# A change to a kernel

A Trainium2 kernel in Tile. Each change is traced through the code before it is run; then its result is given, and at the end why.

## The inputs

From the reference program:

~~~python
D_MODEL = 1024
BATCH = 1
SEQ = 256
DEPTH = 1
HGRN_EXPAND = 128
HGRN_WIDTH = D_MODEL
HGRN_HEADS = HGRN_WIDTH // HGRN_EXPAND
HGRN_HEAD_V = HGRN_WIDTH // HGRN_HEADS
HGRN_CHUNK = 16
POOL_WINDOWS = (2, 4, 8, 16)
POOL_GROUPS = len(POOL_WINDOWS)
POOL_WIDTH = D_MODEL
POOL_GROUP_DIM = POOL_WIDTH // POOL_GROUPS
D_FF = 4 * D_MODEL
IN_COLS = 4 * HGRN_WIDTH + POOL_WIDTH + 2 * D_MODEL
DEEPNORM_ALPHA = (2.0 * DEPTH) ** 0.25
DEEPNORM_BETA = (8.0 * DEPTH) ** -0.25
LN_EPS = 1e-5
RMS_EPS = 1e-6
N_MEM = 256
EPS = 1e-6
NEG = -1e30
ROPE_THETA = 10000.0
MOBA_HEADS = 8
MOBA_HD = 64
MOBA_WIDTH = MOBA_HEADS * MOBA_HD
MOBA_BLOCK = 256
MOBA_TOPK = 3
Q_CHUNK = 128
GMLP_GROUPS = 8
GMLP_GD = 64
GMLP_WIDTH = GMLP_GROUPS * GMLP_GD
GMLP_CHUNK = 128
N_BRANCH = 2
IN_COLS_2 = 3 * MOBA_WIDTH + 2 * GMLP_WIDTH + N_BRANCH * D_MODEL
XA_HEADS = 4
XA_HD = 128
XA_WIDTH = XA_HEADS * XA_HD
PEER_HEADS = 8
PEER_NKEYS = 128
PEER_N = PEER_NKEYS * PEER_NKEYS
PEER_DQ = 256
def setup_inputs(seed=0):
    out = dict(first_inputs(seed))
    for name, value in second_inputs(seed + 1).items():
        if name != "x":
            out[name + "_2"] = value
    return out
def setup_inputs(seed=0):
    import zlib
    import numpy as np
    out = dict(_drawn_inputs(seed))
    spreads = {}
    factors = {'lb_logits': 3.216,
     'hgrn_norm_g': 3.805,
     'norm_mix_g_2': 4.353,
     'gmlp_norm_g_2': 6.915,
     'norm_xa_g_2': 8.0,
     'norm_mem_g_2': 8.0,
     'norm_ffn_g_2': 27.84,
     'final_g_2': 31.91}
    for name, (base, spread) in spreads.items():
        noise = np.random.default_rng([zlib.crc32(name.encode()), seed]).standard_normal(out[name].shape)
        drawn = base * np.exp(spread * noise) if base else spread * noise
        out[name] = __import__('jax').numpy.asarray(drawn.astype(out[name].dtype))
    for name, factor in factors.items():
        out[name] = (out[name] * factor).astype(out[name].dtype)
    return out
~~~

## The kernel

This version passes the check below. Parts that the changes do not touch are left out, as marked.

~~~python
import math
import concourse.bass as bass
import concourse.tile as tile
from concourse import mybir
from concourse._compat import with_exitstack
from contextlib import ExitStack
F32 = mybir.dt.float32
F32R = mybir.dt.float32r
I32 = mybir.dt.int32
U32 = mybir.dt.uint32
AF = mybir.ActivationFunctionType
OP = mybir.AluOpType
AX = mybir.AxisListType
P = 128
T = 256
D = 1024
ALPHA = 2.0 ** 0.25
# ... lines 18 to 23 left out
def kernel_body(ctx: ExitStack, tc: tile.TileContext, A: dict, out: bass.AP, dbg=None):
    nc = tc.nc
    V, S, G, PE = nc.vector, nc.scalar, nc.gpsimd, nc.tensor
    const = ctx.enter_context(tc.tile_pool(name="const", bufs=1))
    keep = ctx.enter_context(tc.tile_pool(name="keep", bufs=1))
    raw_p = ctx.enter_context(tc.tile_pool(name="raw", bufs=3))
    sm = ctx.enter_context(tc.tile_pool(name="sm", bufs=2))
    ps_n = ctx.enter_context(tc.tile_pool(name="ps_n", bufs=4, space=bass.MemoryType.PSUM))
# ... lines 32 to 37 stand in the diff
        return big.tile(list(shape), dt, tag="b", name=name)
    def t2(name, shape=(P, 512), dt=F32):
        return sm.tile(list(shape), dt, tag="t2", name=name, bufs=8)
    def bank(pool, name, shape=(P, 512)):
        return pool.tile(list(shape), F32, tag="k", name=name)
    def bn(name):
        return bank(ps_n, name)
    def bp(name, shape=(P, 2, T)):
        return bank(ps_p, name, shape)
    def bs(name, shape=(P, 4, P)):
        return bank(ps_s, name, shape)
    def f32(ap):
        return ap.bitcast(F32)
    def tok(t):
        return slice(t * P, t * P + P)
    ALL = slice(0, T)
    sides = []
    def side(gen, rate=1.0):
# ... lines 56 to 62 stand in the diff
                s[2] -= 1.0
                if next(s[0], None) is None:
                    sides.remove(s)
                    break
    def finish(*which):
        for s in which:
            if s in sides:
                for _ in s[0]:
                    pass
                sides.remove(s)
    def stream(src, n, first=2048):
        c = 0
        while c < n:
            w = min(first if c == 0 else 2048, n - c)
            raw = raw_p.tile([P, 2048], F32, tag="raw", name="raw")
            nc.sync.dma_start(raw[:, :w], src[:, c:c + w])
            for o in range(0, w, 1024):
                pc = spl_p.tile([P, 2, 1024], F32R, tag="w", name="w")
                S.activation(pc[:, 0, :], raw[:, o:o + 1024], AF.Copy)
# ... lines 82 to 88 stand in the diff
        def parts():
            r = []
            for k in range(nk):
                if cur[1] == 1024:
                    cur[0], cur[1] = next(st), 0
                r.append((cur[0], cur[1]))
                cur[1] += P
            return r
        def block(o, b, pp, ts):
            for k in range(nk):
                (hi, lo), f = pp[k]
                PE.matmul(o, hi[:, f:f + P], xh(b, k, ts), start=(k == 0), stop=False)
# ... lines 101 to 115 stand in the diff
                if cur[1] == 1024:
                    pump()
            evac(b0, 2, ps, ALL)
# ... lines 119 to 125 stand in the diff
        ps = [[bn("pn") for _ in range(nh)] for _ in range(2)]
        st = stream(src, nk * n)
        def part(t, pc, k0):
            hi, lo = pc
            for kk in range(pks):
                k = k0 + kk
                for i, (xx, ww) in enumerate(((xh, hi), (xl, hi), (xh, lo))):
                    for h in range(nh):
                        PE.matmul(ps[t][h], xx(k, t), ww[:, kk * n + h * 512:kk * n + h * 512 + 512],
                                  start=(k == 0 and i == 0), stop=(k == nk - 1 and i == 2))
        npc = nk // pks
        held = []
        for i in range(npc):
            pc = next(st)
            if i < npc - tail:
                for t in range(2):
                    part(t, pc, i * pks)
                pump()
# ... lines 144 to 149 stand in the diff
                    pump()
            evac(t, ps[t])
    def xt_of(pair):
        hi, lo = pair
        return (lambda k, t: hi[:, k, tok(t)]), (lambda k, t: lo[:, k, tok(t)])
    def split_to(hi, lo, src):
        S.activation(hi, src, AF.Copy)
        V.tensor_tensor(lo, src, f32(hi), OP.subtract)
    def sigmoid(dst, src):
        S.activation(dst, src, AF.Tanh, scale=0.5)
        V.tensor_scalar(dst, dst, 0.5, 0.5, op0=OP.mult, op1=OP.add)
    def xpair(name):
        return (keep.tile([P, 8, T], F32R, tag="xh", name=name + "h"),
                keep.tile([P, 8, T], F32R, tag="xl", name=name + "l"))
# ... lines 164 to 166 left out
    xs = xpair("x")
    for h in range(4):
        k2 = slice(h * 2, h * 2 + 2)
        nc.scalar.dma_start(xT[:, k2, :], A["xT"][:, k2, :])
    for h in range(4):
        k2 = slice(h * 2, h * 2 + 2)
        split_to(xs[0][:, k2, :], xs[1][:, k2, :], xT[:, k2, :])
    ident = const.tile([P, P], F32, name="ident")
    G.memset(ident, 1.0)
    G.affine_select(ident, ident, pattern=[[1, P]], compare_op=OP.is_equal, fill=0.0, base=0, channel_multiplier=-1)
    hg, psc, g_mix, g_xa, g_mem, g_ffn = (pvec[:, i, :] for i in range(2, 8))
    epsb = const.tile([P, 1], F32, name="epsb")
    G.memset(epsb, RMS_EPS)
    iof = const.tile([P, P], F32, name="iof")
    G.iota(iof, pattern=[[1, P]], base=0, channel_multiplier=0, allow_small_or_imprecise_dtypes=True)
    def rsqrt(src, mul, eps):
        v = sm.tile([P, 1], F32, tag="rs_v", name="rs_v")
        s = sm.tile([P, 1], I32, tag="rs_s", name="rs_s")
        y = sm.tile([P, 1], F32, tag="rs_y", name="rs_y")
        a = sm.tile([P, 1], F32, tag="rs_a", name="rs_a")
# ... lines 187 to 209 stand in the diff
            jk = t2("jk")
            S.activation(jk, z[:, i * 512:i * 512 + 512], AF.Square, accum_out=ss[:, i:i + 1])
        if w > 512:
            V.tensor_tensor(ss[:, 0:1], ss[:, 0:1], ss[:, 1:2], OP.add)
        return rsqrt(ss[:, 0:1], 1.0 / w, RMS_EPS)
    def to_t(half, t, pair, gv=None):
        hi, lo = pair
        for q in range(2):
            src = half(q)
            ps = bs("tr")
            for k in range(4):
                PE.transpose(ps[:, k, :], src[:, k * P:(k + 1) * P], ident)
            k4 = slice(q * 4, q * 4 + 4)
            if gv is None:
                fr = ps
            else:
# ... lines 226 to 238 stand in the diff
    le = const.tile([P, 2, 8], F32, name="le")
    V.tensor_tensor(lmx, pvec[:, 0, :], pvec[:, 1, :], OP.max)
    for i in range(2):
        V.tensor_tensor(le[:, i, :], pvec[:, i, :], lmx, OP.subtract)
    S.activation(le, le, AF.Exp)
    V.tensor_tensor(lmx, le[:, 0, :], le[:, 1, :], OP.add)
    V.reciprocal(lmx, lmx)
    V.tensor_tensor(lb, le[:, 0, :], lmx, OP.mult)
    V.tensor_scalar(oml, lb, -0.5, 0.5, op0=OP.mult, op1=OP.add)
    V.tensor_tensor(lb, lb, oml, OP.add)
    def h4(name):
        x = big.tile([P, 2, 4, T], F32, tag="b", name=name)
        return x[:, 0], x[:, 1]
    msk = {}
    def masks():
        for nm in ("d", 16, 32):
            m = big.tile([P, P], I32, name=f"mask{nm}", bufs=1)
            if nm == "d":
                G.memset(m, 1)
                G.affine_select(m, m, pattern=[[1, P]], compare_op=OP.is_ge, fill=0.0, base=0, channel_multiplier=-1)
                G.affine_select(m, m, pattern=[[-16, 8], [0, 16]], compare_op=OP.is_ge, fill=0.0, base=0,
                                channel_multiplier=1)
            else:
                G.memset(m, 0)
                for s in range(0, P, 2 * nm):
                    G.memset(m[s:s + nm, s + nm:s + 2 * nm], 1)
            msk[nm] = m
    masks()
    scm = big.tile([P, 4, T], F32, name="scm", bufs=1)
    G.memset(scm, 1.0)
    G.memset(scm.rearrange("p h (c s) -> p (h c) s", s=16)[:, :, 0:1], 0.0)
    onesm = big.tile([P, P], F32, name="onesm", bufs=1)
    G.memset(onesm, 1.0 / P)
# ... lines 272 to 276 left out
    cm = big.tile([P, P], F32, name="cm", bufs=1)
    G.memset(cm, 0.0)
    G.affine_select(cm, cm, pattern=[[-1, P]], compare_op=OP.is_ge, fill=NEG, base=0, channel_multiplier=1)
    hst = [None, None]
    def proj_fq(u):
        h0 = u * 4
# ... lines 283 to 299 left out
    def hgrn(u):
        h0 = u * 4
# ... lines 302 to 313 left out
        S.activation(eng, gc, AF.Exp, scale=-1.0)
# ... lines 315 to 350 left out
        for nm, kk, qq in (("d", eng, qd[16]), (16, kd[16], qd[16]), (32, kd[32], qd[32])):
# ... lines 352 to 366 left out
        ps = bs("hs")
        for h in range(4):
            PE.matmul(ps[:, h, :], x128[:, h, 0:P], x128[:, h, P:T], start=True, stop=True)
        S.activation(sx, ps, AF.Copy)
        yield 1
        for t in range(2):
            ps = bs("ho")
            for h in range(4):
                c = slice((h0 + h) * P, (h0 + h + 1) * P)
                PE.matmul(ps[:, h, :], val[:, t, c], sc[t][:, h, :], start=True, stop=(t == 0))
                if t:
                    PE.matmul(ps[:, h, :], val[:, 0, c], sx[:, h, :], start=False, stop=True)
            sq = t2("sq", (P, 4, P))
            S.activation(sq, ps, AF.Square)
            V.tensor_copy(oT[:, h0:h0 + 4, tok(t)], ps)
            yield 1
            ps = bs("hm")
            PE.matmul(ps, onesm, sq, start=True, stop=True)
            S.activation(rr[:, h0:h0 + 4, tok(t)], ps, AF.Ln, bias=epsb)
            yield 1
    def hgrn_end():
        S.activation(rr, rr, AF.Exp, scale=-0.5)
        for h in range(8):
            V.scalar_tensor_tensor(oT[:, h, :], oT[:, h, :], hg[:, h:h + 1], rr[:, h, :], op0=OP.mult, op1=OP.mult)
            if h % 4 == 3:
                yield 1
        for h in range(0, 8, 2):
            c = slice(h, h + 2)
            V.tensor_tensor(oT[:, c, :], oT[:, c, :], sgo[:, c, :], OP.mult)
            split_to(os_[0][:, c, :], os_[1][:, c, :], oT[:, c, :])
            yield 1
    def evac_v(t, ps):
        for h in range(2):
            S.activation(val[:, t, h * 512:h * 512 + 512], ps[h], AF.Copy)
    proj_fq(0)
    proj_fq(1)
# ... lines 403 to 409 stand in the diff
        g = b // 2
        src = pv
        for i in range(g + 1):
            n = 1 << i
            dst = t2("pw", (P, 2, T))
            G.tensor_copy(dst[:, :, :n], src[:, :, :n])
            G.tensor_tensor(dst[:, :, n:], src[:, :, n:], src[:, :, :T - n], OP.add)
            src = dst
        pl = t2("pl", (P, 2, T))
        V.tensor_tensor(pl[:, :, :16], src[:, :, :16], rc[:, g:g + 1, :].to_broadcast([P, 2, 16]), OP.mult)
        V.tensor_scalar(pl[:, :, 16:], src[:, :, 16:], 1.0 / WINDOWS[g], None, op0=OP.mult)
        V.tensor_tensor(pl, pl, pv, OP.subtract)
        split_to(pls[0][:, b:b + 2, :], pls[1][:, b:b + 2, :], pl)
    def evac_p(b, n, ps, ts):
        pv = t2("pv", (P, 2, T))
# ... lines 425 to 433 stand in the diff
            sigmoid(dst[:, b:b + n, ts], ps)
# ... lines 435 to 440 stand in the diff
    def evac_b(b, n, ps, ts):
        for j in range(2):
            V.scalar_tensor_tensor(sgb[:, b + j, :], ps[:, j, :], psc[:, b + j:b + j + 1], sgb[:, b + j, :],
                                   op0=OP.mult, op1=OP.mult)
    gemm_t(A["w_pool"], 8, 2, ((lambda b, k, ts: pls[0][:, (b // 2) * 2 + k, ts]),
                               (lambda b, k, ts: pls[1][:, (b // 2) * 2 + k, ts])), evac_b)
    finish(sde)
    sga = b8("sga")
    gemm_t(A["w_ga"], 8, 8, xk_of(xs), evac_sig(sga))
    ms_ = (b8("mh", dt=F32R), b8("ml", dt=F32R))
    def evac_a(b, n, ps, ts):
        m = t2("mg", (P, 2, T))
        V.tensor_tensor(m, ps, sga[:, b:b + 2, :], OP.mult)
        V.tensor_tensor(m, m, sgb[:, b:b + 2, :], OP.add)
        split_to(ms_[0][:, b:b + 2, :], ms_[1][:, b:b + 2, :], m)
    gemm_t(A["w_a"], 8, 8, xk_of(os_), evac_a)
    xn = b8("xn", (P, 2, D))
    nc.gpsimd.dma_start(xn, A["xn"])
    gb1 = b8("gb1", (P, 2, D))
    for i, nm in enumerate(("ln1_g", "ln1_b")):
        nc.gpsimd.dma_start(gb1[:, i, :], A[nm].to_broadcast([P, D]))
# ... lines 462 to 500 stand in the diff
            cs = rope[:, t, 0, None, None, :].to_broadcast([P, 8, 2, 32])
            sn = rope[:, t, 1, None, :].to_broadcast([P, 8, 32])
            a = t2("ra", (P, 8, 2, 32))
            b = t2("rb", (P, 8, 2, 32))
            V.tensor_tensor(a, p4, cs, OP.mult)
            V.tensor_tensor(b[:, :, 0, :], p4[:, :, 1, :], sn, OP.mult)
            V.tensor_tensor(b[:, :, 1, :], p4[:, :, 0, :], sn, OP.mult)
# ... lines 508 to 521 stand in the diff
    def softmax(e, n, m, scale):
        mx = sm.tile([P, n], F32, tag=f"mx{n}", name="mx")
        V.tensor_reduce(mx, e, AX.X, OP.max)
        V.tensor_tensor(e, e, mx[:, :, None].to_broadcast([P, n, m]), OP.subtract)
        S.activation(e, e, AF.Exp, scale=scale)
# ... lines 527 to 583 stand in the diff
        r = rms_scale(g, 512)
# ... lines 585 to 591 stand in the diff
            for g in range(8):
                PE.matmul(ps[(g % 2) * 64:(g % 2) * 64 + 64, g // 2, :], gvn[:, t, g * 64:g * 64 + 64], wsT[:, g, :],
                          start=True, stop=True)
            z = t2("z", (P, 4, P))
            V.tensor_tensor(z, ps, bsb, OP.add)
            V.tensor_tensor(z, z, ug[:, :, tok(t)], OP.mult)
            split_to(zs[0][:, :, tok(t)], zs[1][:, :, tok(t)], z)
            yield 1
    sdg = side(gating(), 0.3)
    sda = side(attend(), 0.8)
    sga2 = b8("sga2")
    sgb2 = b8("sgb2")
    gemm_t(A["w2_ga"], 8, 8, xk_of(h2s), evac_sig(sga2))
    gemm_t(A["w2_gb"], 8, 8, xk_of(h2s), evac_sig(sgb2))
    finish(sdg)
    m2s = (b8("m2h", dt=F32R), b8("m2l", dt=F32R))
    def evac_yb(b, n, ps, ts):
# ... lines 609 to 614 stand in the diff
        V.tensor_tensor(m, m, sgb2[:, b:b + 2, :], OP.add)
        split_to(m2s[0][:, b:b + 2, :], m2s[1][:, b:b + 2, :], m)
    gemm_t(A["moba_w"], 8, 4, xk_of(oas), evac_ya)
    h3s = xpair("h3")
    def residual(pair, gv):
        def f(t, ps):
            for h in range(2):
                c = slice(h * 512, h * 512 + 512)
# ... lines 623 to 648 stand in the diff
        for j in range(0, 4, 2):
            ps = bs("xs", (P, 2, T))
            for u in range(2):
                PE.matmul(ps[:, u, :], xq[:, j + u, tok(t)], mk[:, j + u, :], start=True, stop=True)
            S.activation(e[:, j:j + 2, :], ps, AF.Copy)
        softmax(e, 4, T, P ** -0.5)
        es.append(e)
    gemm_n(A["xa_v"], 8, 512, xt_of(mTs), evac_mv)
    for t in range(2):
        e = es[t]
        pts = []
        for s in range(2):
            ps = bs("tr")
            for h in range(4):
                PE.transpose(ps[:, h, :], e[:, h, tok(s)], ident)
            pt = t2("pt", (P, 4, P))
            S.activation(pt, ps, AF.Copy)
            pts.append(pt)
        ps = bs("xo")
        for h in range(4):
            for s in range(2):
                PE.matmul(ps[:, h, :], mvv[:, s, h * P:h * P + P], pts[s][:, h, :], start=(s == 0), stop=(s == 1))
        split_to(oxs[0][:, :, tok(t)], oxs[1][:, :, tok(t)], ps)
    h4s = xpair("h4")
    gemm_n(A["xa_o"], 4, 1024, xt_of(oxs), residual(h4s, g_ffn), tail=4)
    if dbg:
        dbg("x4", x2)
    phase.close()
    big = ctx.enter_context(tc.tile_pool(name="act", bufs=13))
    spl_p = ctx.enter_context(tc.tile_pool(name="spl2", bufs=3))
    skT = b8("skT", (P, 16, P))
    nc.gpsimd.dma_start(skT, A["subkeys"])
    sco = [b8(f"sco{t}", (P, 16, P)) for t in range(2)]
# ... lines 682 to 688 left out
    I1, I2, GH, GL = (rt[:, i, :] for i in range(4))
    done = [0]
    def routing():
        tmp = []
        for t in range(2):
# ... lines 694 to 697 left out
            cs = ra[:, 512:1152].rearrange("p (h a b) -> p h a b", a=10, b=8)
# ... lines 699 to 705 left out
        for hp in range(16):
# ... lines 707 to 711 left out
        for t in range(2):
            va, ixf, cs, tv, gf, rf, c9, js, ii, ix, tp, gr, re = tmp[t]
# ... lines 714 to 721 left out
            for h in range(8):
                top16(tv[:, h, :], tp[:, h, :], cs[:, h, :, :].rearrange("p a b -> p (a b)"))
                yield 1
# ... lines 725 to 728 left out
            V.scalar_tensor_tensor(c9, gf, 9.0, rf, op0=OP.is_equal, op1=OP.mult)
            V.tensor_scalar(js[:, 0], gf, -1.0, 0.0, op0=OP.add, op1=OP.max)
            V.tensor_tensor(js[:, 0], js[:, 0], c9, OP.add)
            V.tensor_tensor(js[:, 1], rf, c9, OP.subtract)
            V.tensor_scalar(gf, gf, 1.0, 8.0, op0=OP.is_equal, op1=OP.mult)
            V.tensor_tensor(js[:, 1], js[:, 1], gf, OP.add)
            yield 1
            V.tensor_tensor(rf, tv, tv[:, :, 0:1].to_broadcast([P, 8, 16]), OP.subtract)
            S.activation(tv, rf, AF.Exp)
            sm8 = sm.tile([P, 8], F32, tag="sm8", name="sm8")
            V.tensor_reduce(sm8, tv, AX.X, OP.add)
            V.reciprocal(sm8, sm8)
            V.tensor_tensor(ii[:, 2], tv, sm8[:, :, None].to_broadcast([P, 8, 16]), OP.mult)
            yield 1
            for w in range(2):
                eq = b8("eq", (P, 8, 16, 16))
                for q in range(2):
                    hh = slice(q * 4, q * 4 + 4)
                    V.tensor_tensor(eq[:, hh].rearrange("p h k j -> p (h k) j"),
                                    js[:, w, hh].rearrange("p h k -> p (h k)")[:, :, None].to_broadcast([P, 64, 16]),
                                    iof[:, None, 0:16].to_broadcast([P, 64, 16]), OP.is_equal)
                    yield 1
                for h in range(8):
                    V.tensor_tensor(eq[:, h], eq[:, h], ixf[:, h, w, None, :].to_broadcast([P, 16, 16]), OP.mult)
                    if h % 4 == 3:
                        yield 1
                for q in range(2):
# ... lines 756 to 761 stand in the diff
            V.tensor_copy(rt[:, 0:2, tok(t)], ps[:, 0:2, :])
            gh = sm.tile([P, P], F32R, tag="gh", name="gh", bufs=1)
            S.activation(gh, ps[:, 2, :], AF.Copy)
            V.tensor_copy(GH[:, tok(t)], f32(gh))
# ... lines 766 to 785 stand in the diff
        def evac(b, n, ps, ts):
            S.activation(act[g][:, b:b + n, :], ps, AF.Gelu_apprx_tanh)
# ... lines 788 to 813 stand in the diff
        st = stream(A["peer_up"][:, g * 8192:(g + 1) * 8192], 8192)
        for i0 in range(0, 8, 2):
            wh = t2("wh", (P, 2, T), F32R)
            wl = t2("wl", (P, 2, T), F32R)
            src = act[g][:, i0:i0 + 2, :]
            split_to(wh, wl, src)
            for j in range(2):
                hi, lo = next(st)
                beg = first and i0 == 0 and j == 0
                end = last and i0 == 6 and j == 1
                for t in range(2):
                    for n, (x, w) in enumerate(((wh, hi), (wl, hi), (wh, lo))):
                        for h in range(2):
                            PE.matmul(yps[t][h], x[:, j, tok(t)], w[:, h * 512:h * 512 + 512], start=(beg and n == 0),
# ... lines 828 to 831 left out
    finish(sdr)
    sr = side(route(0, 4), 0.6)
    for g in range(6, 13):
        down(g)
    finish(sr)
# ... lines 837 to 839 left out
    sr = side(route(4, 6), 0.6)
# ... lines 841 to 844 left out
    finish(sr)
# ... lines 846 to 860 left out
def _layout(inputs):
# ... lines 862 to 869 left out
    def tok(x):
        return np.ascontiguousarray(x.reshape(2, P, D).transpose(1, 0, 2))
# ... lines 872 to 881 left out
    for nm in ("ln1_g", "ln1_b", "ln2_g", "ln2_b"):
# ... lines 883 to 886 left out
    for i, nm in enumerate(("w_q", "w_f", "w_i", "w_o", "w_p", "w_ga", "w_gb")):
# ... lines 888 to 894 left out
    for i, nm in enumerate(("w2_q", "w2_k", "w2_v", "w2_u", "w2_gv")):
        r[nm] = (tl if nm == "w2_u" else nat)(w[:, i * 512:(i + 1) * 512])
    for i, nm in enumerate(("w2_ga", "w2_gb")):
# ... lines 898 to 933 left out
~~~

## The check

Each version is built for the chip and then run in the instruction-level simulator with its race detector on. The run must end, and the outputs must be finite and agree with the reference within bounds. A version can fail by a data race, a semaphore race, a deadlock, NaN or inf, wrong values, a read of memory that it has not written, or a refusal by the build. The simulator fills memory that was never written with NaN and refuses most reads of bytes that still belong to an earlier tile. Tile gives a tile its slot at its first write; tiles of one tag take their slots in the order in which the code first writes them, while other ready work may be reordered; a deadlock over slots is found when the kernel is built.

## Change 1, to the kernel above

~~~diff
--- before.py
+++ after.py
@@ -32,6 +32,7 @@
     ps_p = ctx.enter_context(tc.tile_pool(name="ps_p", bufs=2, space=bass.MemoryType.PSUM))
     ps_s = ctx.enter_context(tc.tile_pool(name="ps_s", bufs=2, space=bass.MemoryType.PSUM))
     phase = ctx.enter_context(ExitStack())
+    ctx.enter_context(tc.manual_schedule(engines={mybir.EngineType.PE}))
     big = phase.enter_context(tc.tile_pool(name="big", bufs=10))
     spl_p = phase.enter_context(tc.tile_pool(name="spl", bufs=6))
     def b8(name, shape=(P, 8, T), dt=F32):
@@ -56,7 +57,15 @@
         s = [gen, rate, 0.0]
         sides.append(s)
         return s
+    deferred = []
+    def later(fn, n=1):
+        deferred.append([n, fn])
     def pump():
+        for d in list(deferred):
+            d[0] -= 1
+            if d[0] <= 0:
+                deferred.remove(d)
+                d[1]()
         for s in list(sides):
             s[2] += s[1]
             while s[2] >= 1.0:
@@ -82,7 +91,7 @@
                 V.tensor_tensor(pc[:, 1, :], raw[:, o:o + 1024], f32(pc[:, 0, :]), OP.subtract)
                 yield pc[:, 0, :], pc[:, 1, :]
             c += w
-    def gemm_t(src, nblk, nk, xs, evac, head=0, first=2048):
+    def gemm_t(src, nblk, nk, xs, evac, head=0, first=2048, pre=None):
         xh, xl = xs
         st = stream(src, nblk * nk * P, first)
         cur = [None, 1024]
@@ -101,15 +110,17 @@
                 PE.matmul(o, hi[:, f:f + P], xl(b, k, ts), start=False, stop=False)
                 PE.matmul(o, lo[:, f:f + P], xh(b, k, ts), start=False, stop=(k == nk - 1))
         if head:
-            hp = [parts() for _ in range(4)]
+            hp = [parts() for _ in range(head)]
             for t in range(2):
-                ps = bp("pth", (P, 4, P))
-                for b in range(4):
+                if pre:
+                    pre(t)
+                ps = bp("pth", (P, head, P))
+                for b in range(head):
                     block(ps[:, b, :], b, hp[b], tok(t))
                     if b % 2:
                         pump()
-                evac(0, 4, ps, tok(t))
-        for b0 in range(4 if head else 0, nblk, 2):
+                evac(0, head, ps, tok(t))
+        for b0 in range(head, nblk, 2):
             ps = bp("pt")
             for j in range(2):
                 block(ps[:, j, :], b0 + j, parts(), ALL)
@@ -119,7 +130,7 @@
     def xk_of(pair):
         hi, lo = pair
         return (lambda b, k, ts: hi[:, k, ts]), (lambda b, k, ts: lo[:, k, ts])
-    def gemm_n(src, nk, n, xs, evac, tail=2):
+    def gemm_n(src, nk, n, xs, evac, tail=2, pre=None):
         xh, xl = xs
         nh = n // 512
         pks = 1024 // n
@@ -144,6 +155,8 @@
             else:
                 held.append((pc, i * pks))
         for t in range(2):
+            if pre:
+                pre(t)
             for i, (pc, k0) in enumerate(held):
                 part(t, pc, k0)
                 if i % 2:
@@ -187,23 +200,25 @@
         V.tensor_scalar(v, src, mul, eps, op0=OP.mult, op1=OP.add)
         V.tensor_scalar(s, v.bitcast(I32), 1, None, op0=OP.logical_shift_right)
         V.tensor_scalar(y.bitcast(I32), s, -1.0, float(0x5F3759DF), op0=OP.mult, op1=OP.add)
+        c = 1.0
         for _ in range(3):
             V.scalar_tensor_tensor(a, y, y, v, op0=OP.mult, op1=OP.mult)
-            V.tensor_scalar(a, a, -0.5, 1.5, op0=OP.mult, op1=OP.add)
-            V.tensor_tensor(y, y, a, OP.mult)
+            V.scalar_tensor_tensor(y, a, -3.0 * c * c, y, op0=OP.add, op1=OP.mult)
+            c = -2.0 * c ** 3
+        V.tensor_scalar(y, y, 1.0 / c, None, op0=OP.mult)
         return y
-    def layer_norm(z, gb, dst):
+    def add_norm(x, ps, gb, dst):
         st = sm.tile([P, 2, 6], F32, tag="bst", name="bst")
         mv = sm.tile([P, 2], F32, tag="bmv", name="bmv")
-        for i in range(2):
-            V.bn_stats(st[:, i, :], z[:, i * 512:i * 512 + 512])
+        cs = [slice(h * 512, h * 512 + 512) for h in range(2)]
+        for h, c in enumerate(cs):
+            V.scalar_tensor_tensor(x[:, c], x[:, c], ALPHA, ps[h], op0=OP.mult, op1=OP.add)
+            V.bn_stats(st[:, h, :], x[:, c])
         V.bn_aggr(mv, st)
         r = rsqrt(mv[:, 1:2], 1.0, LN_EPS)
-        for h in range(2):
-            c = slice(h * 512, h * 512 + 512)
-            V.tensor_scalar(dst[:, c], z[:, c], mv[:, 0:1], r, op0=OP.subtract, op1=OP.mult)
-            V.tensor_tensor(dst[:, c], dst[:, c], gb[:, 0, c], OP.mult)
-            V.tensor_tensor(dst[:, c], dst[:, c], gb[:, 1, c], OP.add)
+        for c in cs:
+            V.scalar_tensor_tensor(dst[:, c], x[:, c], mv[:, 0:1], gb[:, 0, c], op0=OP.subtract, op1=OP.mult)
+            V.scalar_tensor_tensor(dst[:, c], dst[:, c], r, gb[:, 1, c], op0=OP.mult, op1=OP.add)
     def rms_scale(z, w=1024):
         ss = sm.tile([P, 2], F32, tag="ss", name="ss")
         for i in range(w // 512):
@@ -226,13 +241,15 @@
                 fr = t2("trs", (P, 4, P))
                 V.tensor_tensor(fr, ps, gv[:, k4, None].to_broadcast([P, 4, P]), OP.mult)
             split_to(hi[:, k4, tok(t)], lo[:, k4, tok(t)], fr)
+    pend = [None, None]
+    def go(t):
+        pend[t]()
     def norm_t(src, t, pair, gv):
         r = rms_scale(src)
-        def half(q):
-            h = t2("nrm")
-            V.tensor_scalar(h, src[:, q * 512:q * 512 + 512], r, None, op0=OP.mult)
-            return h
-        to_t(half, t, pair, gv)
+        hq = [t2("nrm") for _ in range(2)]
+        for q in range(2):
+            V.tensor_scalar(hq[q], src[:, q * 512:q * 512 + 512], r, None, op0=OP.mult)
+        pend[t] = lambda: to_t(lambda q: hq[q], t, pair, gv)
     lb = const.tile([P, 8], F32, name="lb")
     oml = const.tile([P, 8], F32, name="oml")
     lmx = const.tile([P, 8], F32, name="lmx")
@@ -403,7 +420,7 @@
     val = b8("val", (P, 2, D))
     oT = b8("oT")
     rr = b8("rr")
-    sd0 = side(hgrn(0))
+    sd0 = side(hgrn(0), 1.3)
     gemm_n(A["w_i"], 8, 1024, xt_of(xs), evac_v)
     pls = (b8("plh", dt=F32R), b8("pll", dt=F32R))
     def pool_side(b, pv):
@@ -425,9 +442,8 @@
         V.tensor_copy(pv, ps)
         pool_side(b, pv)
     finish(sd0)
-    sd1 = side(hgrn(1))
+    sd1 = side(hgrn(1), 1.3)
     gemm_t(A["w_p"], 8, 8, xk_of(xs), evac_p)
-    finish(sd1)
     sgo = b8("sgo")
     def evac_sig(dst):
         def f(b, n, ps, ts):
@@ -435,6 +451,7 @@
         return f
     gemm_t(A["w_o"], 8, 8, xk_of(xs), evac_sig(sgo))
     os_ = (b8("oh", dt=F32R), b8("ol", dt=F32R))
+    finish(sd1)
     sde = side(hgrn_end())
     sgb = b8("sgb")
     gemm_t(A["w_gb"], 8, 8, xk_of(xs), evac_sig(sgb))
@@ -462,39 +479,38 @@
     x1 = b8("x1", (P, 2, D))
     x1s = xpair("x1")
     def evac_mix(t, ps):
-        for h in range(2):
-            c = slice(h * 512, h * 512 + 512)
-            V.scalar_tensor_tensor(xn[:, t, c], xn[:, t, c], ALPHA, ps[h], op0=OP.mult, op1=OP.add)
-        layer_norm(xn[:, t, :], gb1, x1[:, t, :])
-        to_t(lambda q: x1[:, t, q * 512:q * 512 + 512], t, x1s)
+        add_norm(xn[:, t, :], ps, gb1, x1[:, t, :])
+        pend[t] = lambda: to_t(lambda q: x1[:, t, q * 512:q * 512 + 512], t, x1s)
     gemm_n(A["w_out"], 8, 1024, xt_of(ms_), evac_mix, tail=4)
     hs = [(b8(f"f{i}h", dt=F32R), b8(f"f{i}l", dt=F32R)) for i in range(4)]
     def evac_up(b, n, ps, ts):
-        r = t2("r", (P, n, 512 // n))
+        r = t2("r", (P, n, ts.stop - ts.start))
         S.activation(r, ps, AF.Relu)
         V.tensor_tensor(r, r, r, OP.mult)
         hi, lo = (x[:, b % 8:b % 8 + n, ts] for x in hs[b // 8])
         split_to(hi, lo, r)
-    gemm_t(A["w_up"], 32, 8, xk_of(x1s), evac_up, head=4)
+    gemm_t(A["w_up"], 32, 8, xk_of(x1s), evac_up, head=4, pre=go)
     gb2 = b8("gb2", (P, 2, D))
     for i, nm in enumerate(("ln2_g", "ln2_b")):
         nc.gpsimd.dma_start(gb2[:, i, :], A[nm].to_broadcast([P, D]))
     x2 = keep.tile([P, 2, D], F32, name="x2")
     h2s = xpair("h2")
     def evac_down(t, ps):
-        for h in range(2):
-            c = slice(h * 512, h * 512 + 512)
-            V.scalar_tensor_tensor(x1[:, t, c], x1[:, t, c], ALPHA, ps[h], op0=OP.mult, op1=OP.add)
-        layer_norm(x1[:, t, :], gb2, x2[:, t, :])
+        add_norm(x1[:, t, :], ps, gb2, x2[:, t, :])
         norm_t(x2[:, t, :], t, h2s, g_mix)
     gemm_n(A["w_down"], 32, 1024,
            ((lambda k, t: hs[k // 8][0][:, k % 8, tok(t)]),
             (lambda k, t: hs[k // 8][1][:, k % 8, tok(t)])), evac_down, tail=4)
     if dbg:
         dbg("x2", x2)
-    rope = b8("rope", (P, 2, 2, 32))
+    def two(name, dt=F32):
+        x = b8(name, (P, 2, 1024), dt)
+        return x[:, 0, :], x[:, 1, :]
+    ug, rope = two("ug")
+    ug = ug.rearrange("p (k t) -> p k t", t=T)
+    rope = rope[:, 0:128].rearrange("p (t two d) -> p t two d", two=2, d=32)
     nc.gpsimd.dma_start(rope, A["rope"])
-    qk = [b8(f"qk{i}", (P, 4, T)) for i in range(2)]
+    qk = [x.rearrange("p (k t) -> p k t", t=T) for x in two("qk")]
     def evac_qk(i):
         def f(t, ps):
             p4 = ps[0].rearrange("p (h two d) -> p h two d", two=2, d=32)
@@ -508,14 +524,16 @@
             V.tensor_tensor(a[:, :, 0, :], a[:, :, 0, :], b[:, :, 0, :], OP.subtract)
             V.tensor_tensor(a[:, :, 1, :], a[:, :, 1, :], b[:, :, 1, :], OP.add)
             af = a.rearrange("p h two d -> p (h two d)")
-            pt = bs("tr")
-            for k in range(4):
-                PE.transpose(pt[:, k, :], af[:, k * P:k * P + P], ident)
-            S.activation(qk[i][:, :, tok(t)], pt, AF.Copy)
+            def turn():
+                pt = bs("tr")
+                for k in range(4):
+                    PE.transpose(pt[:, k, :], af[:, k * P:k * P + P], ident)
+                S.activation(qk[i][:, :, tok(t)], pt, AF.Copy)
+            later(turn, 2)
         return f
     for i, nm in enumerate(("w2_q", "w2_k")):
-        gemm_n(A[nm], 8, 512, xt_of(h2s), evac_qk(i), tail=4 if i == 0 else 2)
-    av = b8("av", (P, 2, 512))
+        gemm_n(A[nm], 8, 512, xt_of(h2s), evac_qk(i), tail=4 if i == 0 else 2, pre=None if i else go)
+    av, gvn = (x.rearrange("p (t n) -> p t n", n=512) for x in two("av"))
     def evac_av(t, ps):
         S.activation(av[:, t, :], ps[0], AF.Copy)
     gemm_n(A["w2_v"], 8, 512, xt_of(h2s), evac_av)
@@ -527,57 +545,74 @@
         V.tensor_reduce(mx, e, AX.X, OP.add)
         V.reciprocal(mx, mx)
         V.tensor_tensor(e, e, mx[:, :, None].to_broadcast([P, n, m]), OP.mult)
-    oas = (b8("oah", (P, 4, T), F32R), b8("oal", (P, 4, T), F32R))
+    oas = [x.rearrange("p (k t) -> p k t", t=T) for x in two("oa", F32R)]
     def attend():
-        for t in range(2):
+        units = [(t, h0) for t in range(2) for h0 in (0, 4)]
+        es, ps_ = {}, {}
+        def scores(i):
+            t, h0 = units[i]
             nk = P * (t + 1)
-            for h0 in (0, 4):
-                e = b8("e", (P, 4, nk))
-                for j in range(2):
-                    ps = bs("as", (P, 2, T))
-                    for u in range(2):
-                        h = h0 + j + 2 * u
-                        r = slice((h % 2) * 64, (h % 2) * 64 + 64)
-                        PE.matmul(ps[:, u, :nk], qk[0][r, h // 2, tok(t)], qk[1][r, h // 2, :nk],
-                                  start=True, stop=True)
-                    V.tensor_tensor(e[:, j::2, t * P:nk], ps[:, :, t * P:nk],
-                                    cm[:, None, :].to_broadcast([P, 2, P]), OP.add)
-                    if t:
-                        S.activation(e[:, j::2, :P], ps[:, :, :P], AF.Copy)
+            if t == 0:
+                e = t2("e", (P, 4, nk))
+            else:
+                if h0 == 0:
+                    es["t"] = two("e")
+                e = es["t"][h0 // 4].rearrange("p (h s) -> p h s", s=nk)
+            es[i] = e
+            for j in range(2):
+                ps = bs("as", (P, 2, T))
+                for u in range(2):
+                    h = h0 + j + 2 * u
+                    r = slice((h % 2) * 64, (h % 2) * 64 + 64)
+                    PE.matmul(ps[:, u, :nk], qk[0][r, h // 2, tok(t)], qk[1][r, h // 2, :nk], start=True, stop=True)
+                V.tensor_tensor(e[:, j::2, t * P:nk], ps[:, :, t * P:nk], cm[:, None, :].to_broadcast([P, 2, P]),
+                                OP.add)
+                if t:
+                    S.activation(e[:, j::2, :P], ps[:, :, :P], AF.Copy)
+        def turn(i):
+            t, h0 = units[i]
+            ps_[i] = []
+            for s in range(t + 1):
+                ps = bs("tr")
+                for h in range(4):
+                    PE.transpose(ps[:, h, :], es[i][:, h, tok(s)], ident)
+                pt = t2("pt", (P, 4, P))
+                S.activation(pt, ps, AF.Copy)
+                ps_[i].append(pt)
+        def output(i):
+            t, h0 = units[i]
+            ps = bs("ao", (P, 2, P))
+            for h in range(4):
+                o = ps[(h % 2) * 64:(h % 2) * 64 + 64, h // 2, :]
+                for s in range(t + 1):
+                    PE.matmul(o, av[:, s, (h0 + h) * 64:(h0 + h) * 64 + 64], ps_[i][s][:, h, :], start=(s == 0),
+                              stop=(s == t))
+            c = (slice(None), slice(h0 // 2, h0 // 2 + 2), tok(t))
+            split_to(oas[0][c], oas[1][c], ps)
+        for i in range(4 + 3):
+            if 0 <= i - 3:
+                output(i - 3)
                 yield 1
-                softmax(e, 4, nk, 0.125)
+            if 0 <= i - 2 < 4:
+                turn(i - 2)
                 yield 1
-                pts = []
-                for s in range(t + 1):
-                    ps = bs("tr")
-                    for h in range(4):
-                        PE.transpose(ps[:, h, :], e[:, h, tok(s)], ident)
-                    pt = t2("pt", (P, 4, P))
-                    S.activation(pt, ps, AF.Copy)
-                    pts.append(pt)
+            if i < 4:
+                scores(i)
                 yield 1
-                ps = bs("ao", (P, 2, P))
-                for h in range(4):
-                    o = ps[(h % 2) * 64:(h % 2) * 64 + 64, h // 2, :]
-                    for s in range(t + 1):
-                        PE.matmul(o, av[:, s, (h0 + h) * 64:(h0 + h) * 64 + 64], pts[s][:, h, :], start=(s == 0),
-                                  stop=(s == t))
-                c = (slice(None), slice(h0 // 2, h0 // 2 + 2), tok(t))
-                split_to(oas[0][c], oas[1][c], ps)
+            if i < 4:
+                t, h0 = units[i]
+                softmax(es[i], 4, P * (t + 1), 0.125)
                 yield 1
-    ug = b8("ug", (P, 4, T))
     def evac_u(b, n, ps, ts):
         S.activation(ug[:, b:b + n, ts], ps, AF.Gelu_apprx_tanh)
-    gng = b8("gng", (P, 512))
+    gc_ = b8("gc_", (P, 16, P))
+    wsT, bsb = gc_[:, 0:8, :], gc_[:, 8:12, :]
+    gng = gc_[:, 12:16, :].rearrange("p a b -> p (a b)")
     nc.gpsimd.dma_start(gng, A["gmlp_g"].to_broadcast([P, 512]))
-    wsT = b8("wsT", (P, 12, P))
-    bsb = wsT[:, 8:12, :]
-    wsT = wsT[:, 0:8, :]
     nc.gpsimd.dma_start(wsT, A["w_s"])
     G.affine_select(wsT, wsT, pattern=[[0, 8], [1, P]], compare_op=OP.is_ge, fill=0.0, base=0, channel_multiplier=-1)
     for s in range(2):
         nc.gpsimd.dma_start(bsb[s * 64:s * 64 + 64], A["b_s"][s:s + 1].to_broadcast([64, 4, P]))
-    gvn = b8("gvn", (P, 2, 512))
     def evac_gv(t, ps):
         g = gvn[:, t, :]
         S.activation(g, ps[0], AF.Gelu_apprx_tanh)
@@ -585,7 +620,7 @@
         V.scalar_tensor_tensor(g, g, r, gng, op0=OP.mult, op1=OP.mult)
     gemm_n(A["w2_gv"], 8, 512, xt_of(h2s), evac_gv)
     gemm_t(A["w2_u"], 4, 8, xk_of(h2s), evac_u)
-    zs = (b8("zh", (P, 4, T), F32R), b8("zl", (P, 4, T), F32R))
+    zs = [x.rearrange("p (k t) -> p k t", t=T) for x in two("z", F32R)]
     def gating():
         for t in range(2):
             ps = bs("gz")
@@ -609,6 +644,18 @@
         V.tensor_tensor(sgb2[:, b:b + 2, :], ps, sgb2[:, b:b + 2, :], OP.mult)
     gemm_t(A["gmlp_w"], 8, 4, xk_of(zs), evac_yb)
     finish(sda)
+    mem = b8("mem", (P, 2, D))
+    nc.gpsimd.dma_start(mem, A["mem"])
+    mTs = (b8("mTh", dt=F32R), b8("mTl", dt=F32R))
+    def mem_side():
+        for t in range(2):
+            norm_t(mem[:, t, :], t, mTs, g_mem)
+            f = pend[t]
+            for _ in range(3):
+                yield 1
+            f()
+            yield 1
+    sdm = side(mem_side())
     def evac_ya(b, n, ps, ts):
         m = t2("mg", (P, 2, T))
         V.tensor_tensor(m, ps, sga2[:, b:b + 2, :], OP.mult)
@@ -623,26 +670,23 @@
                 V.tensor_tensor(x2[:, t, c], x2[:, t, c], ps[h], OP.add)
             norm_t(x2[:, t, :], t, pair, gv)
         return f
-    mem = b8("mem", (P, 2, D))
-    nc.gpsimd.dma_start(mem, A["mem"])
-    mTs = (b8("mTh", dt=F32R), b8("mTl", dt=F32R))
-    for t in range(2):
-        norm_t(mem[:, t, :], t, mTs, g_mem)
-    mk = b8("mk", (P, 4, T))
+    mk, mvv = two("mk")
+    mk = mk.rearrange("p (k t) -> p k t", t=T)
+    mvv = mvv.rearrange("p (t n) -> p t n", n=512)
     def evac_mk(b, n, ps, ts):
         S.activation(mk[:, b:b + n, ts], ps, AF.Copy)
-    mvv = b8("mvv", (P, 2, 512))
     def evac_mv(t, ps):
         S.activation(mvv[:, t, :], ps[0], AF.Copy)
+    finish(sdm)
     gemm_n(A["w2_out"], 8, 1024, xt_of(m2s), residual(h3s, g_xa), tail=4)
     gemm_t(A["xa_k"], 4, 8, xk_of(mTs), evac_mk)
     if dbg:
         dbg("x3", x2)
-    xq = b8("xq", (P, 4, T))
+    xq = two("xq")[0].rearrange("p (k t) -> p k t", t=T)
     def evac_xq(b, n, ps, ts):
         S.activation(xq[:, b:b + n, ts], ps, AF.Copy)
-    gemm_t(A["xa_q"], 4, 8, xk_of(h3s), evac_xq, head=4)
-    oxs = (b8("oxh", (P, 4, T), F32R), b8("oxl", (P, 4, T), F32R))
+    gemm_t(A["xa_q"], 4, 8, xk_of(h3s), evac_xq, head=4, pre=go)
+    oxs = [x.rearrange("p (k t) -> p k t", t=T) for x in two("ox", F32R)]
     es = []
     for t in range(2):
         e = b8("e", (P, 4, T))
@@ -756,6 +800,8 @@
                     hh = slice(q * 4, q * 4 + 4)
                     V.tensor_reduce(ii[:, w, hh], eq[:, hh], AX.X, OP.add)
                     yield 1
+            yield 1
+            yield 1
             ps = bs("rt")
             for i in range(3):
                 PE.transpose(ps[:, i, :], ii[:, i].rearrange("p h k -> p (h k)"), ident)
@@ -766,20 +812,22 @@
             V.tensor_tensor(GL[:, tok(t)], ps[:, 2, :], GH[:, tok(t)], OP.subtract)
             yield 1
     def evac_pq(b, n, ps, ts):
-        q = t2("pq", (P, n, 512 // n))
+        q = t2("pq", (P, n, ts.stop - ts.start))
         S.activation(q, ps, AF.Copy)
-        for t in range(2):
-            if not ts.start <= t * P < ts.stop:
-                continue
-            pp = bs("sk", (P, n, P))
-            for j in range(n):
-                PE.matmul(pp[:, j, :], q[:, j, t * P - ts.start:t * P - ts.start + P], skT[:, b + j, :],
-                          start=True, stop=True)
-            S.activation(sco[t][:, b:b + n, :], pp, AF.Copy)
-        if ts.stop == T:
-            done[0] = b + n
+        def scores():
+            for t in range(2):
+                if not ts.start <= t * P < ts.stop:
+                    continue
+                pp = bs("sk", (P, n, P))
+                for j in range(n):
+                    PE.matmul(pp[:, j, :], q[:, j, t * P - ts.start:t * P - ts.start + P], skT[:, b + j, :],
+                              start=True, stop=True)
+                S.activation(sco[t][:, b:b + n, :], pp, AF.Copy)
+            if ts.stop == T:
+                done[0] = b + n
+        later(scores, 1)
     sdr = side(routing(), 1.5)
-    gemm_t(A["peer_q"], 16, 8, xk_of(h4s), evac_pq, head=4)
+    gemm_t(A["peer_q"], 16, 8, xk_of(h4s), evac_pq, head=2, pre=go)
     act = {}
     def down(g):
         act[g] = b8(f"act{g}")
@@ -788,26 +836,32 @@
         gemm_t(A["peer_down"][:, g * 8192:(g + 1) * 8192], 8, 8, xk_of(h4s), evac)
     def route(g0, ng):
         n = ng * 8
-        for t0 in range(0, T, 8):
-            ps = bs("gt", (P, 8, n))
-            o1 = big.tile([P, 8, P], F32R, tag="o1", name="o1", bufs=2)
-            eq = t2("eq", (P, 8, n))
-            oh = t2("oh", (P, 8, n), F32R)
-            ol = t2("ol", (P, 8, n), F32R)
-            for u in range(6):
-                G.tensor_scalar(o1[:, u, :], iof, I1[:, t0 + u:t0 + u + 1], None, op0=OP.is_equal)
-            V.tensor_tensor(o1[:, 6:8, :], iof[:, None, :].to_broadcast([P, 2, P]),
-                            I1[:, t0 + 6:t0 + 8, None].to_broadcast([P, 2, P]), OP.is_equal)
-            V.tensor_tensor(eq, iof[:, None, g0 * 8:g0 * 8 + n].to_broadcast([P, 8, n]),
-                            I2[:, t0:t0 + 8, None].to_broadcast([P, 8, n]), OP.is_equal)
-            for o, g in ((oh, GH), (ol, GL)):
-                V.tensor_tensor(o, eq, g[:, t0:t0 + 8, None].to_broadcast([P, 8, n]), OP.mult)
-            for u in range(8):
-                for i, o2 in enumerate((oh, ol)):
-                    PE.matmul(ps[:, u, :], o1[:, u, :], o2[:, u, :], start=(i == 0), stop=(i == 1))
-            for g in range(g0, g0 + ng):
-                a = act[g][:, :, t0:t0 + 8]
-                V.tensor_tensor(a, a, ps[:, :, (g - g0) * 8:(g - g0) * 8 + 8].rearrange("p t i -> p i t"), OP.mult)
+        prev = None
+        for t0 in range(0, T + 8, 8):
+            if t0 < T:
+                o1 = big.tile([P, 8, P], F32R, tag="o1", name="o1", bufs=2)
+                eq = t2("eq", (P, 8, n))
+                oh = t2("oh", (P, 8, n), F32R)
+                ol = t2("ol", (P, 8, n), F32R)
+                for u in range(6):
+                    G.tensor_scalar(o1[:, u, :], iof, I1[:, t0 + u:t0 + u + 1], None, op0=OP.is_equal)
+                V.tensor_tensor(o1[:, 6:8, :], iof[:, None, :].to_broadcast([P, 2, P]),
+                                I1[:, t0 + 6:t0 + 8, None].to_broadcast([P, 2, P]), OP.is_equal)
+                V.tensor_tensor(eq, iof[:, None, g0 * 8:g0 * 8 + n].to_broadcast([P, 8, n]),
+                                I2[:, t0:t0 + 8, None].to_broadcast([P, 8, n]), OP.is_equal)
+                for o, g in ((oh, GH), (ol, GL)):
+                    V.tensor_tensor(o, eq, g[:, t0:t0 + 8, None].to_broadcast([P, 8, n]), OP.mult)
+            if prev:
+                s0, p1, ph, pl = prev
+                ps = bs("gt", (P, 8, n))
+                for u in range(8):
+                    for i, o2 in enumerate((ph, pl)):
+                        PE.matmul(ps[:, u, :], p1[:, u, :], o2[:, u, :], start=(i == 0), stop=(i == 1))
+                for g in range(g0, g0 + ng):
+                    a = act[g][:, :, s0:s0 + 8]
+                    V.tensor_tensor(a, a, ps[:, :, (g - g0) * 8:(g - g0) * 8 + 8].rearrange("p t i -> p i t"),
+                                    OP.mult)
+            prev = (t0, o1, oh, ol)
             yield 1
     yps = [[None, None], [None, None]]
     def up(g, first, last):
~~~

### Trace

1. The hunks, in order.
- `tc.manual_schedule(engines={PE})` keeps TensorE in program order.
- `later`/`deferred` run closures in `pump`.
- `gemm_t` takes `head` as a count and gains `pre`; `gemm_n` gains `pre`.
- `rsqrt` is rescaled, and `layer_norm` becomes `add_norm`.
- `norm_t` stores its transposes in `pend[t]`, holding two `t2` tiles.
- `hgrn` runs at rate 1.3, and `finish(sd1)` moves behind `w_o`.
- `evac_mix`/`evac_down` use `pend`; `evac_up`/`evac_pq` take their widths from `ts`.
- `two()` packs pairs of 4 KiB tiles into one `b` slot (ug/rope, qk, av/gvn, oa, e, z, mk/mvv, xq, ox); `gc_` packs wsT, bsb and gng.
- `attend` is pipelined over four units, and `mem` becomes a side.
- `routing` gets two yields, the `sk` matmuls are deferred, `peer_q` has head=2, and `route` runs one group behind.

2. PE order. asks about order: with TensorE fixed to code order, it is enough that every tag fits its slots when the code is read serially. Was there a place that needed reordering? In `peer_q` the old `hp` held 4 pieces while `spl2` has `bufs=3`: piece 0 is last read at t=1, b=0, behind t=0, b=3, which needs piece 3. In fixed order that would deadlock. `gemm_t(A["peer_q"], 16, 8, ..., head=2, pre=go)` holds 2 pieces of 3. The other `head=4` calls (w_up, xa_q) run with `spl`, `bufs=6`. The gemm_n calls with `tail=4` hold 4 of 6.

3. PSUM. `ps_n` has 4 banks, and a 1024-wide gemm_n uses exactly 2 × 2. `ps_p` has 2 and `ps_s` has 2, total 8. Deferred closures and printed side bodies take a `bs` bank and evacuate it before taking another two. `pump` runs between finished `block` calls, or between parts whose groups sit in other banks, so a `start` elsewhere does not clear their bits. The Trainium skill ties the clear to bank × quadrant. In `output(i)` each head's s loop closes before the next head starts in that bank. In `scores`, h = h0+j+2u has one parity per bank, so one row tile writes it.

4. `rsqrt`. With y = cY and A = Y²v: a = c²A, and (a−3c²)y = c³(A−3)Y = −2c³·Y_next. The values of c are 1, −2, 16, −8192. The constants are −3, −12, −768, and the final multiply is 1/−8192. Signs and scale agree; intermediates stay finite.

5. `add_norm`. x becomes ALPHA·x + ps, then (x−mean)·g, then ·r + b. Each instruction has at most one PSUM tensor input and fp32 scalars. The stats are read after both `bn_stats`. This equals the old formula.

6. Who writes the operands before `pre=go`? evac_mix sets `pend[0]` and `pend[1]`. w_up then calls `go(0)` before the tok(0) blocks and `go(1)` before the tok(1) blocks; blocks from 4 on read ALL after both. evac_down → w2_q has tail=4 with npc = 8/2 = 4, so the first loop runs no `part` and nothing reads h2s before `pre(t)`. residual(h3s) → xa_q pre=go; xa_k in between reads mTs only. residual(h4s) → peer_q pre=go. Could mem_side overwrite a pending entry? It captures `f = pend[t]`, and `finish(sdm)` comes before w2_out refills `pend`. No entry is lost.

7. Do the pended tiles survive? `hq` sits in `sm`, not in `phase`, so h4's four tiles outlive `phase.close()`. t2 order is jk, jk, nrm, nrm, jk, jk, nrm, nrm, then trs; the jk slots are free by then. 4 held of 8, plus short-lived ones.

8. Deferred `turn` of evac_qk, n=2. w2_q has 2 pumps per t. evac(0) is drained at the second pump of t=1, evac(1) in w2_k's body pumps. w2_k has tail=2: evac(0) sees one pump, and w2_v's two body pumps drain both. attend begins later, so qk is written. The closures bind a call's own t, a and i.

9. Deferred `sk` scores, n=1. Head t=0 is drained at t=1's pump after b=1; t=1 at block 2. `done[0]` rises only after the copy into sco. The last (b=14) needs a pump behind peer_q. The lines before `finish(sdr)` are left out; printed code resumes with `range(6, 13)`, so downs 0–5 with their pumps should stand there. The width `ts.stop - ts.start` gives (P,2,128) in the head and (P,2,256) after, both within 2 KiB.

10. `attend`. i=0: scores 0; i=1: scores 1; i=2: turn 0, scores 2; i=3: output 0, turn 1, scores 3; i=4: output 1, turn 2; i=5: output 2, turn 3; i=6: output 3. Indices stay in 0..3. The t=0 e is 4×128×4 = 2 KiB, which fits t2. For t=1, `two("e")` is made at unit 2 and unit 3 uses half 1, reshaped to 4×256. Softmax of each unit precedes its turn. t2 peak is about 3.

11. Slots of `b` (10 of 8 KiB). Around attention: ug/rope, qk, av/gvn, oa, gc_, z, e, sga2, sgb2 = 9. At moba_w: oa, sga2, sgb2, m2h, m2l, mem, mTh, mTl = 8. In the MLP: x1, eight f tiles, gb2 = 10, gb1 and xn being finished. Each `two` is 2×1024×4 = 8192 bytes; rope takes 128 elements, gng 4×128 = 512. All fit.

12. sgo against hgrn(1). w_p has 8 pumps at 1.3, about 10 yields; sgo's first write comes after two more pumps. Live then: val, oT, rr, plh, pll, sgo = 6, leaving 4 for what hgrn(1) still holds. Its tile lines are left out; the printed tail needs x128, sx, sc. The count cannot be completed; it is the residual deadlock risk. val's readers and os_ writers stay ordered: `finish(sd1)` precedes `side(hgrn_end())`.

13. `route`. At t0 the new o1 is written while the previous one is unread: 2 of 2. t2 holds ph, pl, eq, oh, ol = 5, plus wh, wl = 7 of 8 if up overlaps. Trip t0=0 has no prev; t0=8 uses s0=0; t0=256 writes nothing and handles s0=248. Every group of 8 is multiplied once, and `finish(sr)` drains the last.

14. Weighing. No certain fault shows. The riskiest places are sgo's slot beside hgrn(1) under fixed PE order, and the h2s/h4s reads behind `pend`. The latter close on `pre(t)` before `part`/`block`, and the spl2 shortage closes on `head=2`. The forecast is a pass, with a slot deadlock in the unprinted hgrn section as the main alternative.

Verdict before the run: it passes the check (chance of passing: 80 in 100).

### Result

The version passed the check.

## Why change 1 passed

A near version deadlocked:

~~~text
DeadlockException: Deadlock detected!
Tile e_4967 (needed by I-4971, InstTensorTensor from kernel.py::557) is waiting for a slot of tag 'b' of pool 'big' (bufs=10); all of that tag's slots are held by av_4505, e_4878, gvn_4596, qk0_4295, qk1_4296, sga2_4819, ug_4588, wsT_4591, zh_4817, zl_4818.
Tile gz_5074 (needed by I-5075, InstMatmult from kernel.py::620) is waiting for a slot of tag 'k' of pool 'ps_s' (bufs=2); all of that tag's slots are held by as_4968, as_4972.
[cut]
~~~

From that version to this one (the hunks that bear on the fault; 9 others are left out):

~~~diff
--- before.py
+++ after.py
@@ -504,7 +504,12 @@
     if dbg:
         dbg("x2", x2)
-    rope = b8("rope", (P, 2, 2, 32))
+    def two(name, dt=F32):
+        x = b8(name, (P, 2, 1024), dt)
+        return x[:, 0, :], x[:, 1, :]
+    ug, rope = two("ug")
+    ug = ug.rearrange("p (k t) -> p k t", t=T)
+    rope = rope[:, 0:128].rearrange("p (t two d) -> p t two d", two=2, d=32)
     nc.gpsimd.dma_start(rope, A["rope"])
-    qk = [b8(f"qk{i}", (P, 4, T)) for i in range(2)]
+    qk = [x.rearrange("p (k t) -> p k t", t=T) for x in two("qk")]
     def evac_qk(i):
         def f(t, ps):
@@ -529,5 +534,5 @@
     for i, nm in enumerate(("w2_q", "w2_k")):
         gemm_n(A[nm], 8, 512, xt_of(h2s), evac_qk(i), tail=4 if i == 0 else 2, pre=None if i else go)
-    av = b8("av", (P, 2, 512))
+    av, gvn = (x.rearrange("p (t n) -> p t n", n=512) for x in two("av"))
     def evac_av(t, ps):
         S.activation(av[:, t, :], ps[0], AF.Copy)
@@ -548,5 +553,11 @@
             t, h0 = units[i]
             nk = P * (t + 1)
-            es[i] = e = b8("e", (P, 4, nk))
+            if t == 0:
+                e = t2("e", (P, 4, nk))
+            else:
+                if h0 == 0:
+                    es["t"] = two("e")
+                e = es["t"][h0 // 4].rearrange("p (h s) -> p h s", s=nk)
+            es[i] = e
             for j in range(2):
                 ps = bs("as", (P, 2, T))
@@ -593,17 +604,14 @@
                 softmax(es[i], 4, P * (t + 1), 0.125)
                 yield 1
-    ug = b8("ug", (P, 4, T))
     def evac_u(b, n, ps, ts):
         S.activation(ug[:, b:b + n, ts], ps, AF.Gelu_apprx_tanh)
-    gng = b8("gng", (P, 512))
+    gc_ = b8("gc_", (P, 16, P))
+    wsT, bsb = gc_[:, 0:8, :], gc_[:, 8:12, :]
+    gng = gc_[:, 12:16, :].rearrange("p a b -> p (a b)")
     nc.gpsimd.dma_start(gng, A["gmlp_g"].to_broadcast([P, 512]))
-    wsT = b8("wsT", (P, 12, P))
-    bsb = wsT[:, 8:12, :]
-    wsT = wsT[:, 0:8, :]
     nc.gpsimd.dma_start(wsT, A["w_s"])
     G.affine_select(wsT, wsT, pattern=[[0, 8], [1, P]], compare_op=OP.is_ge, fill=0.0, base=0, channel_multiplier=-1)
     for s in range(2):
         nc.gpsimd.dma_start(bsb[s * 64:s * 64 + 64], A["b_s"][s:s + 1].to_broadcast([64, 4, P]))
-    gvn = b8("gvn", (P, 2, 512))
     def evac_gv(t, ps):
         g = gvn[:, t, :]
@@ -613,5 +621,5 @@
     gemm_n(A["w2_gv"], 8, 512, xt_of(h2s), evac_gv)
     gemm_t(A["w2_u"], 4, 8, xk_of(h2s), evac_u)
-    zs = (b8("zh", (P, 4, T), F32R), b8("zl", (P, 4, T), F32R))
+    zs = [x.rearrange("p (k t) -> p k t", t=T) for x in two("z", F32R)]
     def gating():
         for t in range(2):
~~~

The place most easily broken is the `b` tag of `big` (10 slots of 8 KiB) during `attend()`. TensorE now runs in code order, and `scores(1)` comes before `turn(0)`, which releases unit 0's scores.

In the near version each 4 KiB tile took a whole slot. The message lists ten holders: `ug`, `qk0`, `qk1`, `av`, `gvn`, `wsT`, `zh`, `zl`, `sga2` and `e_4878`. `e_4967` finds no slot, so the add `I-4971` cannot evacuate its scores. `as_4968` and `as_4972` keep both `ps_s` banks, and the `gz_5074` matmul waits for one. The transposes of `turn(0)`, which would free `e_4878` (likely unit 0), stand behind that matmul.

In the passing version `two(...)` pairs `ug` with `rope`, the two `qk` halves, `av` with `gvn`, and the two `z` halves. `gc_` holds `wsT`, `bsb` and `gng`. With `sga2` that is 6 slots, and `e = t2("e", (P, 4, nk))` takes the t = 0 scores out of the tag. With `oa`, `sgb2` and the one paired `e` for t = 1 the count is at most 9 of 10.

The deciding rule, that a first write needs a free slot and that the build detects the cycle, comes from the stated check and the message. The fixed TensorE order comes from the code.

On a chip. No chip run of this version is shown, and a pass in the simulator leaves that open.

The trace in hindsight. Step 11 decided it: its nine holders around attention recount to 9 of 10 slots, and step 10 correctly puts the t = 0 scores, 4×128×4 = 2048 bytes, in `t2`. The closing step ranked sgo and `pend` as riskiest and did not draw the cycle through `scores(1)`, the two `ps_s` banks and `turn(0)`; its count closes that risk all the same. Step 12 rested on the left-out tile lines of `hgrn`, and step 9 on left-out lines for the pumps behind `peer_q`. The pass settles both doubts for the build and the simulator.

To carry over. When one engine is fixed to code order and a side generator is pipelined, count the slots of each tag at the new unit's first write, with every small tile counted as a full slot. Then check that the instruction that frees a holder does not stand behind one whose wait for a slot or a PSUM bank depends on that holder being freed.
